# A change to a kernel

A Trainium2 kernel in Tile. Each change is traced through the code before it is run; then its result is given, and at the end why.

## The inputs

From the reference program:

~~~python
D_MODEL = 1024
BATCH = 1
SEQ = 2048
DEPTH = 1
GRID_W = 64
CTX_LEN = 256
D_MIX = D_MODEL
F_WIDTH = D_MIX // 4
N_FGROUPS = 4
FGROUP_DIM = F_WIDTH // N_FGROUPS
SSD_WIDTH = D_MIX - F_WIDTH
SSD_HEAD_DIM = 64
SSD_HEADS = SSD_WIDTH // SSD_HEAD_DIM
SSD_GROUPS = 4
HEADS_PER_GROUP = SSD_HEADS // SSD_GROUPS
D_STATE = 128
BC_WIDTH = SSD_GROUPS * D_STATE
CONV_DIM = SSD_WIDTH + 2 * BC_WIDTH
D_CONV = 7
CHUNK = 128
XBC_OFF = F_WIDTH + SSD_WIDTH
IN_WIDTH = XBC_OFF + CONV_DIM + 2 * SSD_HEADS
D_FF = -(-8 * D_MODEL // (3 * 256)) * 256
N_MOD = 6
EPS = 1e-6
kernel_name = 'fourier_ssd_hybrid_prefix_block'
_drawn_inputs = setup_inputs
def setup_inputs(seed: int = 0) -> dict:
    key = jax.random.key(seed)
    ks = jax.random.split(key, 24)
    nrm = lambda k, shape, fan_in: jax.random.normal(k, shape, jnp.float32) * fan_in ** -0.5
    gain = lambda k, n: 1.0 + 0.05 * jax.random.normal(k, (DEPTH, n), jnp.float32)
    dt0 = jnp.exp(jax.random.uniform(ks[10], (DEPTH, 2, SSD_HEADS), jnp.float32)
                  * (math.log(0.1) - math.log(0.001)) + math.log(0.001))
    return {
        'x': jax.random.normal(ks[0], (BATCH, SEQ, D_MODEL), jnp.float32),
        'c': jax.random.normal(ks[1], (BATCH, D_MODEL), jnp.float32),
        'ctx': jax.random.normal(ks[2], (BATCH, CTX_LEN, D_MODEL), jnp.float32),
        'c_ctx': jax.random.normal(ks[3], (D_MODEL,), jnp.float32),
        'w_ada': nrm(ks[4], (DEPTH, D_MODEL, N_MOD * D_MODEL), D_MODEL),
        'b_ada': 0.01 * jax.random.normal(ks[5], (DEPTH, N_MOD * D_MODEL), jnp.float32),
        'g_pre_mix': gain(ks[6], D_MODEL),
        'g_post_mix': gain(ks[7], D_MODEL),
        'g_pre_ffn': gain(ks[8], D_MODEL),
        'g_post_ffn': gain(ks[9], D_MODEL),
        'w_in': nrm(ks[11], (DEPTH, D_MODEL, IN_WIDTH), D_MODEL),
        'conv_w': nrm(ks[12], (DEPTH, CONV_DIM, D_CONV), D_CONV),
        'conv_b': 0.01 * jax.random.normal(ks[13], (DEPTH, CONV_DIM), jnp.float32),
        'dt_bias': dt0 + jnp.log(-jnp.expm1(-dt0)),
        'a_log': jnp.log(jax.random.uniform(ks[14], (DEPTH, 2, SSD_HEADS), jnp.float32, 1.0, 16.0)),
        'd_skip': 1.0 + 0.1 * jax.random.normal(ks[15], (DEPTH, SSD_HEADS), jnp.float32),
        'g_ssd': gain(ks[16], SSD_WIDTH),
        'w_out': nrm(ks[17], (DEPTH, D_MIX, D_MODEL), D_MIX),
        'w_gate': nrm(ks[18], (DEPTH, D_MODEL, D_FF), D_MODEL),
        'w_up': nrm(ks[19], (DEPTH, D_MODEL, D_FF), D_MODEL),
        'w_down': nrm(ks[20], (DEPTH, D_FF, D_MODEL), D_FF),
    }
def setup_inputs(seed=0):
    import zlib
    import numpy as np
    out = dict(_drawn_inputs(seed))
    spreads = {}
    factors = {'ctx': 5.439, 'c_ctx': 3.494, 'b_ada': 3.351, 'conv_b': 8.0, 'd_skip': 27.769}
    for name, (base, spread) in spreads.items():
        noise = np.random.default_rng([zlib.crc32(name.encode()), seed]).standard_normal(out[name].shape)
        drawn = base * np.exp(spread * noise) if base else spread * noise
        out[name] = __import__('jax').numpy.asarray(drawn.astype(out[name].dtype))
    for name, factor in factors.items():
        out[name] = (out[name] * factor).astype(out[name].dtype)
    return out
~~~

## The kernel

This version passes the check below. Parts that the changes do not touch are left out, as marked.

~~~python
import heapq
import math
from contextlib import ExitStack
from types import SimpleNamespace
import numpy as np
import concourse.bass as bass
import concourse.tile as tile
from concourse import mybir
from concourse._compat import with_exitstack
F32 = mybir.dt.float32
F32R = mybir.dt.float32r
BF16 = mybir.dt.bfloat16
# ... lines 13 to 17 left out
P = 128
D = 1024
KD = D // P
SEQ = 2048
CTX = 256
NCH = SEQ // P
# ... lines 24 to 27 left out
NH = 12
HD = 64
# ... lines 30 to 59 left out
class Pace:
# ... lines 61 to 79 left out
    def step(self, chain):
        self.t = chain.t
        wait = next(chain.gen, self)
        chain.done = wait is self
# ... lines 84 to 92 left out
    def drain(self, *chains):
        self.forced += 1
        for chain in chains:
            while not chain.done:
                issued = self.issued
                self.step(chain)
                if self.issued == issued and not chain.done and self.heap:
                    other = heapq.heappop(self.heap)[2]
                    if not other.done:
                        if other is not chain:
# ... lines 103 to 131 left out
def fourier_ssd_block(ctx, tc, a):
    nc = tc.nc
    pace = Pace()
    V, S, G, T = (Paced(e, n, pace) for e, n in
# ... lines 136 to 153 left out
    wp = ctx.enter_context(tc.tile_pool(name="wp", bufs=2))
    gs = ExitStack()
    cq = gs.enter_context(tc.tile_pool(name="cq", bufs=1))
    g_ = gs.enter_context(tc.tile_pool(name="g", bufs=2))
# ... lines 158 to 165 left out
    def act(slot, dt=F32R, shape=(P, KD, 512)):
# ... lines 167 to 170 left out
        raw = wp.tile(shape, F32, tag="raw", name="raw", bufs=4)
        dma(raw, src)
        return raw
    def wparts(raw, shape, engine=V, first=None, pool=wp, tags=("hi", "lo")):
# ... lines 175 to 177 left out
        engine.tensor_tensor(lo, raw, hi.bitcast(F32), op=ALU.subtract)
# ... lines 179 to 181 left out
    def rsqrt_steps(ssq, n, scale, out):
# ... lines 183 to 186 left out
        G.tensor_tensor(y, ms, mhalf[:, 0:n], op=ALU.pow)
# ... lines 188 to 194 left out
    def steps(gen, n=99):
        for _ in range(n):
            if next(gen, 0) == 0:
                return
# ... lines 199 to 209 left out
    def load_rows(pool, src, tags=("xt",) * 4):
        xt = []
        for t, rows in enumerate(src):
            xx = pool.tile([P, D], F32, tag=tags[t], name="xt", bufs=4 if tags[t] == "xt" else 2)
            dma(xx, rows)
            xt.append(xx)
        return xt
    def norm_steps(pool, xt, junk="v"):
        n = len(xt)
        ssq = pool.tile([P, 4], F32, tag="ssq", name="ssq")
        for t in range(n):
            jk = pool.tile([P, D], BF16, tag=junk, name="junk")
            S.activation(jk, xt[t], AF.Square, accum_out=ssq[:, t : t + 1])
            yield
        rs = []
        for _ in rsqrt_steps(ssq[:, 0:n], n, 1.0 / D, rs):
            yield
        for t in range(n):
            V.tensor_scalar(xt[t], xt[t], rs[0][:, t : t + 1], None, ALU.mult)
            yield
    def modulate_steps(pool, xt, hi, lo, scol, shcol, psum, tags=("v",), share=False, ks=range(KD)):
        n = len(xt)
        w = n * P
        for k in ks:
            ps = psum()
            for t in range(n):
                T.transpose(ps[:, t * P : (t + 1) * P], xt[t][:, k * P : (k + 1) * P], ident)
# ... lines 237 to 239 left out
            (G if share and k % 4 in (1, 2) else V).tensor_tensor(lo[:, k, 0:w], v[:, 0:w], hi[:, k, 0:w].bitcast(F32),
                                                        op=ALU.subtract)
# ... lines 242 to 270 left out
    def ada_load(half, kb):
        src = w_ada[kb * P : (kb + 1) * P, 0 : 2 * D].rearrange("p (q h c) -> h p q c", q=2, h=2)
# ... lines 273 to 295 left out
    mods_d = [scratch(f"mod{i}", [1, D]) for i in range(4)]
    def ada_steps():
        for i in range(4):
            acc = g_.tile([P, D], F32, tag="adacc", name="adacc", bufs=1)
            for kb in range(KD):
                wa = wp.tile([P, D], F32, tag="raw", name="adaw", bufs=4)
                dma(wa, w_ada[kb * P : (kb + 1) * P, (2 + i) * D : (3 + i) * D])
                yield 4.0
                while pace.window is False:
# ... lines 305 to 308 left out
                else:
                    S.activation(wa, wa, AF.Copy, scale=ccol[:, kb : kb + 1])
                    G.tensor_tensor(acc, acc, wa, op=ALU.add)
                yield 2.0
            br = wp.tile([1, D], F32, tag="raw", name="br", bufs=4)
            yield 2.0
            dma(br, a["b_ada"][:, (2 + i) * D : (3 + i) * D])
# ... lines 316 to 320 left out
            if i != 1:
                gr = wp.tile([1, D], F32, tag="raw", name="gr", bufs=4)
# ... lines 323 to 347 left out
    def project(w, acts, half=None, beside=None):
        ps = mm()
        for i, act_i in enumerate(acts):
            for k in range(KD):
# ... lines 352 to 354 left out
                if k == 5 and act_i[2] == 512:
                    pace.window = pace.window is not None
# ... lines 357 to 361 left out
    def dt_section(acts, sec):
# ... lines 363 to 396 left out
        V.tensor_tensor(z, u, z, op=ALU.mult)
        yield
        V.tensor_tensor(u, z, z, op=ALU.mult)
# ... lines 400 to 411 left out
        V.tensor_tensor(v3(da), v3(dt), b24(aneg), op=ALU.mult)
# ... lines 413 to 420 left out
        V.tensor_tensor(z, ps[:, n24 : 2 * n24], ac, op=ALU.subtract)
# ... lines 422 to 427 left out
        if sec < 2:
# ... lines 429 to 433 left out
            V.tensor_tensor(lda[:, c0 : c0 + nch, :].rearrange("p c h -> p (c h)"), u, ac, op=ALU.subtract)
# ... lines 435 to 441 left out
    def conv(ps, n, row, j, res):
# ... lines 443 to 451 left out
        for k in (2, 4, 1, 5, 0, 6):
# ... lines 453 to 455 left out
            while convs[0] is not u:
# ... lines 457 to 504 left out
    def weighted(ci, d, xt):
        xd = g_.tile([P, NH * HD], F32, tag="xd", name="xd", bufs=1)
        G.tensor_tensor(heads(xd), heads(xt), hb(scs[:, ci, d * NH : (d + 1) * NH]), op=ALU.mult)
        return xd
    def chunk_state(ci, d, xd, bt, h_prev, h, ahead=None):
        es = slice(d * NH, (d + 1) * NH)
        if h_prev is not None:
            G.tensor_tensor(heads(h), heads(h_prev), hb(hdec[:, ci, es]), op=ALU.mult)
        yield
        for hh in range(2):
# ... lines 515 to 520 left out
            if h_prev is None:
# ... lines 522 to 532 left out
    def load_tok(c):
        sec, i = (2, c - NCH) if c >= NCH else divmod(c, 8)
        xt = g_.tile([P, NH * HD], F32, tag="l_x", name="l_x")
        dma(xt, xtok_d[sec][i])
        bt = g_.tile([P, BB * P], F32, tag="l_b", name="l_b")
        dma(bt, btok_d[sec][i])
        return xt, bt
    def scan_steps(sec):
        if sec == 2:
            x0, b0 = load_tok(NCH)
            x1, b1 = load_tok(NCH + 1)
# ... lines 544 to 546 left out
            xd = yield from chunk_state(NCH, 0, xd, b0, None, hf, (NCH + 1, 0, x1))
            xd = yield from chunk_state(NCH + 1, 0, xd, b1, hf, hstate["f"], (NCH + 1, 1, x1))
# ... lines 549 to 572 left out
    def butterfly(dst, src, pool):
        s = pool[:, 0:2, :]
        d = pool[:, 2:4, :]
        G.tensor_tensor(d, src[:, 0:2, :], src[:, 2:4, :], op=ALU.subtract)
# ... lines 577 to 579 left out
        V.tensor_tensor(dst(2), s[:, 0, :], s[:, 1, :], op=ALU.subtract)
        re, im = slice(0, P), slice(P, 2 * P)
        V.tensor_tensor(dst(1)[:, re], d[:, 0, re], d[:, 1, im], op=ALU.add)
        V.tensor_tensor(dst(1)[:, im], d[:, 0, im], d[:, 1, re], op=ALU.subtract)
        V.tensor_tensor(dst(3)[:, re], d[:, 0, re], d[:, 1, im], op=ALU.subtract)
        V.tensor_tensor(dst(3)[:, im], d[:, 0, im], d[:, 1, re], op=ALU.add)
        yield
    def fourier_steps():
        tt = act("B", F32, (P, 4, 4, 256))
        wk = act("B", F32, (P, 4, 4, 256))
        for fb in range(2):
# ... lines 591 to 611 left out
                        turned.append((xx, tm, tn, math.sin(th)))
                    yield from spare()
                    for xx, tm, tn, ci in turned:
                        V.scalar_tensor_tensor(xx[:, 0:P], tn[:, P : 2 * P], -ci, tm[:, 0:P], ALU.mult, ALU.add)
                        V.scalar_tensor_tensor(xx[:, P : 2 * P], tn[:, 0:P], ci, tm[:, P : 2 * P], ALU.mult, ALU.add)
                    yield
            fo = wk[:, 0:2].rearrange("p a b c -> p (a b c)")
            fov = fo.rearrange("p (l q r) -> p r q l", q=4, r=4)
            for p in range(4):
                kf = g_.tile([P, 4, 2, P], F32, tag="xt", name="kf", bufs=4)
                dma(kf, a["k_f"][:, p])
                gg = g_.tile([P, 4, 256], F32, tag="xt", name="gg", bufs=4)
                yield from butterfly(lambda q: gg[:, q, :], tt[:, p], wk[:, 3])
                yield 0.3
                ps = bank()
                for q in range(4):
                    for i in range(2):
                        T.matmul(ps[:, q * P : (q + 1) * P], gg[:, q, i * P : (i + 1) * P], kf[:, q, i, :],
                                 start=i == 0, stop=i == 1)
                S.copy(fov[:, p], ps.rearrange("p (q l) -> p q l", q=4))
                yield
            put(fT_d[fb], fo)
    def group(kind, sec):
        return [(kind, j, sec) for j in range({"z": ZB, "u": 2, "x": XB, "B": BB, "C": CB}[kind])]
    c_, light = group("B", 2) + group("x", 2), group("z", 0)[4:] + group("u", 0)
    blocks = group("z", 0)[:4] + [("dt", 0, 2)]
    for i, blk in enumerate(light + group("B", 0)):
        blocks += c_[i : i + 1] + [blk]
    blocks += c_[8:]
    x_ = group("x", 0)
    blocks += x_[:5] + [("dt", 0, 0)] + x_[5:] + group("C", 0)
    u_, b_, x_, z_ = group("u", 1), group("B", 1), group("x", 1), group("z", 1)
    cl = group("C", 1)
    blocks += u_ + [("dt", 0, 1)] + b_ + x_
    blocks += [cl[0], z_[0], cl[1], z_[1], cl[2], cl[3]] + z_[2:]
    def modulated(sec, xt, slot, *how):
        s = 1 if sec == 2 else 0
        hi, lo = act(slot), act(slot)
        return (hi, lo, len(xt) * P), modulate_steps(g_, xt, hi, lo, scc[:, s, :], shc[:, s, :], *how)
    wraw, wq = {}, {}
    def want(bi):
        if bi < len(blocks) and blocks[bi][0] != "dt":
            kind, j, sec = blocks[bi]
            c0 = off[kind] + j * P
            wraw[bi] = wload(w_in[:, :, c0 : c0 + P], [P, KD, P])
    def split(bi, *engines, **where):
        if bi in wraw:
            wq[bi] = wparts(wraw.pop(bi), [P, KD, P], *engines, **where)
        yield
    PAIRS = ((3, 2), (1, 0))
    NJ = NF // 2
    GATE_UP = (w_gate, w_up)
    TOGETHER = ((0, 0), (0, NJ - 1), (1, 0))
    def sequence(p, j):
        if (p, j) in TOGETHER:
            return [(m, i) for i in (0, 4, 2, 1, 3, 6, 5) for m in range(2)]
        return [(m, i) for m in range(2) for i in range(7)]
    stream = [("a", p, j, m, i) for p in range(2) for j in range(NJ) for m, i in sequence(p, j)]
    stream += [("d", p, i, f, None) for p in range(2) for i in range(7) for f in range(NJ)]
    quads, sums, ready = {}, {}, {}
    pos = [0, 0]
    quarters, last_use = [], {}
    for n, (kind, p, j, m, i) in enumerate(stream):
        if kind == "a":
            for h in {0: (0,), 1: (0, 1), 2: (0,), 3: ()}.get(i, (1,)):
                if (j + NJ * p, m, h) not in last_use:
                    quarters.append((j + NJ * p, m, h))
                last_use[j + NJ * p, m, h] = n
    def quad_load():
        j, m, h = quarters[len(quads)]
        c = 256 * (j % NJ)
        quads[j, m, h] = wload(GATE_UP[m][:, 4 * h : 4 * h + 4, c : c + 256], [P, 4, 256])
    def quad(j, m, r, h):
# ... lines 685 to 707 stand in the diff
        if kind == "d":
            return down_parts(p, j, m)
        j += NJ * p
        src = weight_block(j, m, i)
        w = wp.tile([P, 2, 4, P], F32R, tag=("hi", "lo")[pos[1] % 2], name="wa")
        S.copy(w[:, 0], src)
        V.tensor_tensor(w[:, 1], src, w[:, 0].bitcast(F32), op=ALU.subtract)
        while len(quads) < len(quarters) and last_use[quarters[len(quads) - 4]] <= pos[1]:
            quad_load()
        return w
    ORDER = ((1, 2, 6, 7, 4, 5, 3), (1, 6, 7, 4, 5, 3, 2))
    PIECE = {1: 0, 2: 1, 4: 2, 5: 3, 6: 4, 7: 5, 3: 6}
    SHARE = (("A", (11, 0), (11, 1)), ("A", (21, 0), (21, 1)), ("q", (11, 2), (22, 2)), ("B", (21, 2), (12, 2)),
             ("C", (12, 0), (12, 1)), ("B", (22, 0), (22, 1))), \
            (("C", (11, 0), (11, 1)), ("A", (12, 0), (12, 1)), ("B", (11, 2), (12, 2)), ("A", (22, 0), (22, 1)),
             ("q", (22, 2), (21, 2)), ("B", (21, 0), (21, 1)))
    wblock = {}
    def qslot(shape, dt=F32):
        return ff.p3.tile(list(shape), dt, tag="q", name="slot")
    def down_load(p, blk, g):
        tag, *share = next(e for e in SHARE[p] if (blk, g) in e)
        if (p, share[0]) not in wblock:
            shape = (P, 2, 4, 512)
            place = qslot(shape) if tag == "q" else act(tag, F32, shape)
            for e in range(2):
                wblock[p, share[e]] = place[:, e]
        n = min(4, NJ - 4 * g)
        k, c = blk // 10 - 1, blk % 10 - 1
        dma(wblock[p, (blk, g)][:, 0:n], w_down[:, k, 4 * g : 4 * g + n, c * 512 : (c + 1) * 512])
    hraw, hpos = {}, [0, 0]
    def hidden_loads(ahead):
        while hpos[0] < min(hpos[1] + ahead + 1, 14 * ((NJ + 1) // 2)):
            pi, f2 = divmod(hpos[0], (NJ + 1) // 2)
            p, i = divmod(pi, 7)
            n = min(2, NJ - 2 * f2)
            raw = wp.tile([P, 2, 512], F32, tag="raw", name="hraw", bufs=4)
            dma(raw[:, 0:n], hgate_d[p][f2][:, 0:n, PIECE[ORDER[p][i]]])
            hraw[pi, f2] = raw
            hpos[0] += 1
    def down_parts(p, i, f):
        hpos[1] = (7 * p + i) * ((NJ + 1) // 2) + f // 2
        hidden_loads(3 if f % 2 == 0 else 2)
        def block(b):
            return wblock[p, (b, f // 4)][:, f % 4]
        def temp():
            return ta[0].tile([P, 512], F32, tag="ws", name="wt", bufs=4)
        def sub(engine, out, x, y):
            engine.tensor_tensor(out, x, y, op=ALU.subtract)
            return out
        i_ = ORDER[p][i]
        if i_ in (1, 5):
            src = block(11)
        elif i_ in (2, 3):
            src = block({2: 21, 3: 22}[i_])
        elif i_ == 6:
            sub(G, block(11), block(12), block(11))
            src = sub(V, temp(), block(22), block(11))
        elif i_ == 7:
            src = sub(G, temp(), block(22), block(12))
        else:
            src = sub(G, temp(), block(11), block(22))
            V.tensor_tensor(src, src, block(21), op=ALU.add)
        w = wp.tile([P, 2, 512], F32R, tag=("hi", "lo")[pos[1] % 2], name="wd")
        S.copy(w[:, 0], src)
        sub(V, w[:, 1], src, w[:, 0].bitcast(F32))
        raw = hraw[7 * p + i, f // 2][:, f % 2]
        tag, bufs = (("xt", 2), ("sg", 3))[pos[1] // 2 % 2]
        h = ta[0].tile([P, 2, 512], F32R, tag=tag, name="hd", bufs=bufs)
        S.copy(h[:, 0], raw)
        sub(V, h[:, 1], raw, h[:, 0].bitcast(F32))
        return w, h
    def fetch(n):
        while pos[1] < min(pos[0] + n, len(stream)):
# ... lines 781 to 786 left out
    x2_d = [scratch(f"x2{c}", [P, D]) for c in range(NCH)]
# ... lines 788 to 790 left out
    def chunk_loads(c, fourier=True):
        ch = SimpleNamespace(c=c)
        s, i = divmod(c, 8)
        cs = slice(i * P, (i + 1) * P)
        ch.xt, ch.bt = load_tok(c)
        ch.hf = g_.tile([P, NH * HD], F32, tag="lh", name="l_h", bufs=1)
        dma(ch.hf, hin_d[c])
        ch.bT = g_.tile([P, BB, P], F32, tag="v", name="l_bT")
        dma(ch.bT, bT_d[s].rearrange("g n q -> n g q")[:, :, cs])
        ch.cT = g_.tile([P, CB, P], F32, tag="l_cT", name="l_cT")
        dma(ch.cT, cT_d[s].rearrange("g n q -> n g q")[:, :, cs])
        off = g_.tile([P, D], F32, tag="u", name="off")
        ch.off = off[:, 0 : NH * HD]
        ch.fch = off[:, NH * HD :].rearrange("p (j q) -> p j q", j=2)
# ... lines 805 to 813 left out
        ch.sz = g_.tile([P, ZB, P], F32, tag="tok", name="l_sz")
# ... lines 815 to 819 left out
    def decay_loads(ch):
        s, i = divmod(ch.c, 8)
        av = acs_d[s][i * 24 : (i + 1) * 24].rearrange("(d h) q -> d h q", d=2)
        ch.ab = []
        for g in range(NG):
            ab = g_.tile([P, 2, HPG, P], F32, tag="xt", name="ab", bufs=4)
# ... lines 826 to 828 left out
    def fourier_split(ch):
        ch.yh = wp.tile([P, KD, P], F32R, tag="hi", name="yh")
        ch.yl = wp.tile([P, KD, P], F32R, tag="lo", name="yl")
        S.copy(ch.yh[:, 0:2, :], ch.fch)
        G.tensor_tensor(ch.yl[:, 0:2, :], ch.fch, ch.yh[:, 0:2, :].bitcast(F32), op=ALU.subtract)
    def state_prep(ch):
        ch.h = hs["b"]
        if ch.c > 0:
            ch.xd = weighted(ch.c, 1, ch.xt)
            hs["b"] = new_h()
            G.tensor_tensor(heads(hs["b"]), heads(ch.h), hb(hdec[:, ch.c, NH:]), op=ALU.mult)
# ... lines 840 to 844 left out
        ch.sc = g_.tile([P, NG, P], F32, tag="sc", name="sc")
        S.copy(ch.sc.rearrange("p g q -> p (g q)"), ps)
        dg = g_.tile([P, NG, P], F32, tag="v", name="dg")
        ch.ds = g_.tile([P, NG], F32, tag="ds", name="ds")
# ... lines 849 to 852 left out
        ch.offb = g_.tile([P, NH * HD], F32, tag="adacc", name="offb", bufs=1)
# ... lines 854 to 882 left out
    def skip_terms(ch):
        dq = g_.tile([P, NH], F32, tag="dq", name="dq")
        V.tensor_tensor(dq.rearrange("p (g r) -> p g r", r=HPG), dtb1[:, ch.c, :].rearrange("p (g r) -> p g r", r=HPG),
                        ch.ds.unsqueeze(2).to_broadcast([P, NG, HPG]), op=ALU.mult)
        V.tensor_tensor(dq, dq, dsk, op=ALU.add)
        yield
        xq = g_.tile([P, NH * HD], F32, tag="xd", name="xq", bufs=1)
        G.tensor_tensor(heads(xq), heads(ch.xt), hb(dq), op=ALU.mult)
        yield
        V.tensor_tensor(ch.offb, ch.offb, xq, op=ALU.add)
        yield
    def decay_shift(ch, g):
        for d in range(2):
            for r in range(HPG):
                e = d * NH + g * HPG + r
                S.activation(ch.ab[g][:, d, r, :], ch.ab[g][:, d, r, :], AF.Identity, bias=lda[:, ch.c, e : e + 1])
    def decay_pick(ch, g):
        w = ch.ab[g][:, 1]
        V.copy_predicated(w, tri[0].bitcast(I32).unsqueeze(1).to_broadcast([P, HPG, P]), ch.ab[g][:, 0])
        S.activation(w, w, AF.Exp)
    def decay_scores(ch, g):
        w = ch.ab[g][:, 1]
        V.tensor_tensor(w, w, ch.sc[:, g, :].unsqueeze(1).to_broadcast([P, HPG, P]), op=ALU.mult)
    def weights(ch):
        decay_shift(ch, 0)
        yield
        for g in range(NG):
            if g + 1 < NG:
                decay_shift(ch, g + 1)
            decay_pick(ch, g)
            yield
            if g > 0:
                decay_scores(ch, g - 1)
                yield
        decay_scores(ch, NG - 1)
        yield
    def outputs_mm(ch):
        ch.yT = pair().rearrange("p a b -> p (a b)")
        for o in (ch.off, ch.offb):
            for j in range(XB):
                T.matmul(ch.yT[:, j * P : (j + 1) * P], o[:, j * P : (j + 1) * P], ident,
                         start=o is ch.off and j % 4 == 0, stop=False, is_transpose=True)
        for h in range(NH):
            T.matmul(ch.yT[(h % 2) * HD : (h % 2 + 1) * HD, (h // 2) * P : (h // 2 + 1) * P],
                     ch.xt[:, h * HD : (h + 1) * HD], ch.ab[h // HPG][:, 1, h % HPG, :],
                     start=False, stop=h in (6, 7, NH - 2, NH - 1))
    def gate(ch):
        ch.yg = g_.tile([P, ZB, P], F32, tag="acc", name="yg")
        V.tensor_tensor(ch.yg.rearrange("p j q -> p (j q)"), ch.yT[:, 0 : ZB * P],
                        ch.sz.rearrange("p j q -> p (j q)"), op=ALU.mult)
        S.copy(ch.yh[:, 2:, :], ch.yg)
    def gate_split(ch):
        V.tensor_tensor(ch.yl[:, 2:, :], ch.yg, ch.yh[:, 2:, :].bitcast(F32), op=ALU.subtract)
        ch.sq = ch.off.rearrange("p (j q) -> p j q", j=ZB)
        S.activation(ch.sq, ch.yg, AF.Square)
    def square_sums(ch):
        sq = ch.sq
        V.tensor_tensor(sq[:, 0:3], sq[:, 0:3], sq[:, 3:6], op=ALU.add)
        V.tensor_tensor(sq[:, 0], sq[:, 0], sq[:, 1], op=ALU.add)
        V.tensor_tensor(sq[:, 0], sq[:, 0], sq[:, 2], op=ALU.add)
    def out_mm(ps, ch, ks, n, of=None):
        of = of or ks
        for k in ks:
            for j, (a_, w_) in enumerate(((ch.yh, wo_hi[n]), (ch.yl, wo_hi[n]), (ch.yh, wo_lo[n]))):
                T.matmul(ps[:, n, :], a_[:, k, :], w_[:, k, :], start=k == of[0] and j == 0,
                         stop=k == of[-1] and j == 2)
    def fourier_mm(ch):
        ch.pf = mm()
        for n in range(2):
            out_mm(ch.pf, ch, (0, 1), n)
    def fourier_out(ch):
        if ch.c > 0:
            ch.o = wp.tile([P, D], F32, tag="raw", name="o", bufs=4)
        S.copy(ch.o, ch.pf.rearrange("p a b -> p (a b)"))
    def group_norm(ch):
        ps = bank()
        T.matmul(ps[:, 0:1], ch.sq[:, 0], ones[:, 0:1], start=True, stop=True)
        ch.r1 = []
        return rsqrt_steps(ps[:, 0:1], 1, 1.0 / (NH * HD), ch.r1)
    def mix_out(ch, pool=g_, tag="v"):
        V.scalar_tensor_tensor(ch.o, ch.py.rearrange("p a b -> p (a b)"), ch.r1[0], ch.o, ALU.mult, ALU.add)
        jk = pool.tile([P, D], BF16, tag=tag, name="jk", bufs=2 if pool is g_ else 4)
        sq = sm.tile([P, 1], F32, tag="sq1", name="sq1", bufs=2)
        S.activation(jk, ch.o, AF.Square, accum_out=sq)
        ch.r2 = []
        return rsqrt_steps(sq, 1, 1.0 / D, ch.r2)
    def mix_scale(ch):
        V.scalar_tensor_tensor(ch.o, ch.o, ch.r2[0], hs["gmix"], ALU.mult, ALU.mult)
    def residual_load(ch):
        if ch.c > 0:
            ch.xr = wp.tile([P, D], F32, tag="raw", name="xr", bufs=4) if ch.c > 2 else g_.tile([P, D], F32, tag="acc", name="xr")
        dma(ch.xr, x_d[ch.c * P : (ch.c + 1) * P, :])
    def residual(ch, engine):
        engine.tensor_tensor(ch.xr, ch.xr, ch.o, op=ALU.add)
        dma(x2_d[ch.c], ch.xr)
    def tile_norm(t, pair, xf, pool, tag, bufs):
        r, q = divmod(t, 4)
        xn = pool.tile([P, D], F32, tag=tag, name="xn", bufs=bufs)
        dma(xn, x2_d[4 * pair[r] + 3 - q])
        sq = sm.tile([P, 1], F32, tag="sq2", name="sq2", bufs=2)
        jk = xf[r][:, :, (3 - q) * P : (4 - q) * P]
        yield
        S.activation(jk, xn.rearrange("p (k q) -> p k q", k=KD), AF.Square, accum_out=sq)
        yield
        rs = rsqrt_cols(sq, 1, 1.0 / D)
        yield
        V.tensor_scalar(xn, xn, rs, None, ALU.mult)
        normed[t] = xn
    def tile_modulate(t, xn, xf, psum, n):
        r, q = divmod(t, 4)
        out = xf[r][:, :, (3 - q) * P : (4 - q) * P]
        for kk in range(0, KD, n):
            ps = psum()
            for k in range(n):
                T.transpose(ps[:, k * P : (k + 1) * P], xn[:, (kk + k) * P : (kk + k + 1) * P], ident)
            yield
            for k in range(n):
                S.activation(out[:, kk + k, :], ps[:, k * P : (k + 1) * P], AF.Identity,
                             bias=mcol[:, kk + k : kk + k + 1], scale=mcol[:, 8 + kk + k : 9 + kk + k])
    normed, third = {}, []
    def third_sum(xf, t):
        if t > 3:
            x = xf[1][:, :, (7 - t) * P : (8 - t) * P]
            V.tensor_tensor(x[:, 0:4], x[:, 4:8], x[:, 0:4], op=ALU.subtract)
    def norms():
        for t in sorted(prep):
            steps(prep[t], 1)
    EARLY = 4
    TILE_AT = (13, 12, 10, 9, 7, 6, 4, 3)
    prep = {}
    last_sz = []
    def chunk_front(ch):
        state_prep(ch)
        yield 2.0
        steps(scores(ch))
        yield
        yield from state_terms(ch)
        yield
        yield from skip_terms(ch)
    def chunk_step(c, ch, nx, pv):
        if nx:
            state_prep(nx)
        outputs_mm(ch)
        if nx:
            decay_loads(nx)
            gate_load(nx)
        r2 = mix_out(pv) if pv else idle
        w = st = sk = score = idle
        if nx:
            score = scores(nx)
            next(score)
            w, st, sk = weights(nx), state_terms(nx), skip_terms(nx)
        gate(ch)
        steps(score)
        gate_split(ch)
        steps(r2)
        if third:
            third_sum(xf, third.pop())
# ... lines 1041 to 1049 left out
        if pv:
            mix_scale(pv)
            residual(pv, G)
# ... lines 1053 to 1058 left out
        ch.py = mm()
# ... lines 1060 to 1081 left out
            prep[t] = tile_norm(t, PAIRS[0], xf, *((wp, "raw", 4) if t % 2 else (g_, "acc", 2)))
            next(prep[t])
        out_mm(ch.py, ch, range(2 + EARLY, KD), 1, range(2, KD))
    def last_step(ch, pv):
# ... lines 1086 to 1088 left out
        r2 = mix_out(pv)
        square_sums(ch)
        steps(r2)
        mix_scale(pv)
        residual(pv, V)
# ... lines 1094 to 1097 left out
        ch.py = mm()
# ... lines 1099 to 1102 left out
        raw = wp.tile([P, 2, 512], F32, tag="raw", name="wo", bufs=4)
        dma(raw, w_out[2 * kp * P : 2 * (kp + 1) * P, n * 512 : (n + 1) * 512].rearrange("(k p) c -> p k c", p=P))
        return raw
    def load_wo(n, slot):
        wo_hi.append(act(slot))
        wo_lo.append(act(slot))
        for kp in range(KD // 2):
            raw = wo_raw.pop(0) if n else wo_load(n, kp)
            for kk in range(2):
# ... lines 1112 to 1114 left out
                V.scalar_tensor_tensor(wo_lo[n][:, k, :], raw[:, kk, :], g, wo_hi[n][:, k, :].bitcast(F32),
                                       ALU.mult, ALU.subtract)
# ... lines 1117 to 1123 left out
    def post_mix_rows():
        hs["gmix"] = g_.tile([P, D], F32, tag="dtp", name="gmix", bufs=1)
# ... lines 1126 to 1144 left out
    with tc.manual_schedule(engines=ordered):
# ... lines 1146 to 1158 left out
        for k in range(KD):
# ... lines 1160 to 1167 left out
            if k in (1, 5):
                steps(split(k // 5, G))
# ... lines 1170 to 1184 left out
        def modulate0(k):
# ... lines 1186 to 1188 left out
            (G if k % 2 else V).tensor_tensor(lo0[:, k], v, hi0[:, k].bitcast(F32), op=ALU.subtract)
        pz = [mm(), mm()]
        nm1, nm2 = norm_steps(g_, xt1, "sc"), norm_steps(g_, xt2, "sc")
        for bi in first:
            for k in range(4):
# ... lines 1194 to 1196 left out
                if q in (3, 5):
                    steps(split(q // 2 + 1, (V, G)[q // 4], pool=g_, tags=("u", "acc")))
# ... lines 1199 to 1236 left out
        for bi in first:
            for k in range(KD):
                if bi == 0:
                    steps(nm2, 3)
                if bi == 1:
                    steps(m02, 1)
                    if k == 1:
                        S.copy(w48[:, :, 0:24], dtraw)
                        V.tensor_tensor(w48[:, :, 24:48], dtraw, w48[:, :, 0:24].bitcast(F32), op=ALU.subtract)
# ... lines 1246 to 1254 left out
        nblk = len(blocks)
        plain = [bi for bi in range(nblk) if blocks[bi][0] != "dt"]
# ... lines 1257 to 1260 left out
        def section_chain(i, slot_free):
            xt = load_rows(g_, section_rows(1, i))
            yield 7.0
            yield from norm_steps(g_, xt, "sc")
# ... lines 1265 to 1267 left out
            chain = [pace.start(modulate_steps(g_, xt, hi, lo, scc[:, 0, :], shc[:, 0, :], bank, ("v",), True, range(o, KD, 2)))
# ... lines 1269 to 1274 left out
        def settled(kinds, sec):
            return all(b in chains and chains[b].done for b in range(2, nblk) if blocks[b][0] in kinds and blocks[b][2] == sec)
        def finish_block(bi, ps):
            kind, j, sec = blocks[bi]
            live = [chains[b] for b in plain if b in chains and not chains[b].done and (blocks[b][2] == 2) == (sec == 2)]
            pace.drain(*live[:-1])
            two = after(bi, 2)
            brief = two < nblk and any(blocks[b][2] == 2 for b in (after(bi, 1), two))
            splits[two] = pace.start(split(two, *((V, V) if brief and blocks[two][2] != 2 else (V,) if brief else (G,))))
# ... lines 1284 to 1292 left out
        first1 = min(b for b in plain if blocks[b][2] == 1)
        bi = 4
        while bi < nblk:
            kind, j, sec = blocks[bi]
            if kind == "dt":
                pace.drain(*[chains[b] for b in chains if blocks[b][0] == "dt"])
# ... lines 1299 to 1314 left out
                want(after(bi, 3))
                pz = [mm(), mm()]
                pace.drain(splits[b1])
                for i, b in ((0, bi), (0, b1), (1, bi), (1, b1)):
                    if i == 1 and b == bi:
                        pace.drain(prep1[1])
                    for k in range(KD):
                        project_step(pz[b - bi], wq[b], acts[1][i], i, k)
                        pace.due()
                    if i == 1:
                        finish_block(b, pz[b - bi])
                fnet = pace.start(when(lambda: settled("u", 1), fourier_steps()))
                bi += 2
                continue
            if bi == plain[-3]:
                pace.window = None
                pace.drain(ada)
                pace.drain(*[chains[b] for b in chains if blocks[b][0] != "z"], scan[1])
                begin_outputs()
                pend.append(chunk_loads(NCH - 1, False))
                front = pace.start(chunk_front(pend[0]), 5.0)
                wts = pace.start(when(lambda: fnet.done, late_steps()), 1.0)
            if bi == plain[-2]:
                pace.hurry = True
            if bi == plain[-1]:
                pace.due()
                pace.drain(fnet, front, wts)
                pace.drain(*late)
                wo1 = load_wo(1, "C")
            if after(bi, 1) == first1:
                ps = project(wq.pop(bi), acts[sec], lambda: begun.update({1: True}))
            elif bi == plain[-1]:
                ps = project(wq.pop(bi), acts[sec], beside=wo1)
            else:
                ps = project(wq.pop(bi), acts[sec])
            finish_block(bi, ps)
            if kind == "x" and j == XB - 1:
                scan[sec] = pace.start(when(lambda sec=sec: settled("xB", sec), scan_steps(sec)), 8.0)
            bi += 1
        fourier_split(pend[0])
        pace.window = None
        pace.drain(chains[plain[-1]], chains[plain[-2]])
        wo_rest.append(wo1)
        post_mix_rows()
        xf = [act("A", F32) for _ in range(2)]
        ch, pv = pend[0], None
        gate_load(ch)
        nx = chunk_loads(NCH - 2)
        ff = SimpleNamespace()
        def feed_forward(ch, r1):
            gs.close()
            ff.p3 = ctx.enter_context(tc.tile_pool(name="p3", bufs=3, reuse_waits="tile"))
            ta.append(ctx.enter_context(tc.tile_pool(name="ta", bufs=2, reuse_waits="tile")))
            ff.x = xs0 = Blocks(xf)
            xs0.parts(0)
            fetch(1)
            steps(r1)
            xs0.parts(4)
            rows = ff.p3.tile([P, 4, D], F32, tag="q", name="rows")
            hs["gmix"], ch.xr, ch.o = (rows[:, i] for i in range(3))
            dma(hs["gmix"], mods_d[0].rearrange("a d -> (a d)").partition_broadcast(P))
            residual_load(ch)
            fourier_out(ch)
            quad_load()
            fetch(2)
        hgate_d = [[scratch(f"hg{p}{j}", [P, 2, 7, 512]) for j in range((NJ + 1) // 2)] for p in range(2)]
        def slot(i):
            tag = "qBBCqqC"[i]
            if tag == "q":
                return ff.p3.tile([P, 2, 4, 512], F32R, tag="q", name="slot")
            return act(tag, F32R, (P, 2, 4, 512))
        def mbank(tag):
            return ff.pac.tile([P, 512], F32, tag=tag, name="m" + tag, bufs=1)
# ... lines 1388 to 1402 stand in the diff
                V.tensor_tensor(sl[:, 1], src, sl[:, 0].bitcast(F32), op=ALU.subtract)
        def gate_up(p, blocks, step, last):
            late = idle
            for j in range(NJ):
                together = (p, j) in TOGETHER
                if together:
                    step(99)
                bb = mm()
                b1 = [bb[:, m, :] for m in range(2)]
                sg = None
                st = [SimpleNamespace(b={}) for _ in range(2)]
                for m, i in sequence(p, j):
                    s = st[m]
                    if i in (1, 2, 3):
                        s.b[i] = mbank(({1: "m2", 2: "m0", 3: "m2"}, {1: "t", 2: "m1", 3: "t"})[m][i] if together else f"m{i - 1}")
                    ps = b1[m] if i in (0, 4) else s.b[{5: 2, 6: 3}.get(i, i)]
                    w, x = next_w(), blocks.slots[i]
                    for k in range(4):
                        for n, (wi, xi) in enumerate(((0, 0), (0, 1), (1, 0))):
                            T.matmul(ps, w[:, wi, k, :], x[:, xi, k, :], start=i < 4 and k == 0 and n == 0,
                                     stop=k == 3 and n == 2, skip_group_check=i > 3)
                    if i in (3, 4) and m == 0 and sg is None:
                        sg = [ta[0].tile([P, 2, 512], F32, tag="sg", name="sg", bufs=3) for _ in range(2)]
                    if i == 0:
                        s.u2 = ta[0].tile([P, 512], F32, tag="u", name="u2", bufs=4)
                        S.copy(s.u2, ps)
                    elif i in (1, 2):
                        if i == 1:
                            V.tensor_tensor(s.u2, s.u2, ps, op=ALU.add)
                        if 1 in s.b and 2 in s.b:
                            s.u3 = ta[0].tile([P, 512], F32, tag="u", name="u3", bufs=4)
                            V.tensor_tensor(s.u3, s.u2, s.b[2], op=ALU.add)
                    else:
                        part = {4: (0, 0), 6: (0, 1), 5: (1, 0), 3: (1, 1)}[i]
                        out = sg[part[0]][:, part[1]] if sg else None
                        if i == 4:
                            if m == 0:
                                S.activation(out, ps, AF.Silu)
                            else:
                                V.tensor_tensor(out, out, ps, op=ALU.mult)
                        else:
                            u = s.u3 if i == 3 else s.u2
                            if m == 0:
                                V.tensor_tensor(out, u, ps, op=ALU.add)
                                S.activation(out, out, AF.Silu)
                            else:
                                if together:
                                    c = s.u3 if i == 6 else u
                                else:
                                    c = u if i != 5 else ta[0].tile([P, 512], F32, tag="u", name="c", bufs=4)
                                V.tensor_tensor(c, u, ps, op=ALU.add)
                                (V if together or i == 6 else G).tensor_tensor(out, out, c, op=ALU.mult)
                    if j == NJ - 1 and m == 1:
                        last(i)
                    if (m, i) == (0, 2):
                        steps(late)
                    step()
                    yield
                late = hidden(p, j, sg, j == NJ - 1)
                next(late)
            steps(late)
        def hidden(p, j, sg, last):
            (a11, a21), (a12, a22) = ((sg[r][:, 0], sg[r][:, 1]) for r in range(2))
            s = ta[0].tile([P, 4, 512], F32, tag="hs", name="hs", bufs=1)
            e = V if last else G
            e.tensor_tensor(s[:, 0], a21, a22, op=ALU.add)
            e.tensor_tensor(s[:, 1], s[:, 0], a11, op=ALU.subtract)
            G.tensor_tensor(s[:, 2], a11, a21, op=ALU.subtract)
            G.tensor_tensor(s[:, 3], a12, s[:, 1], op=ALU.subtract)
            yield 1
            out = hgate_d[p][j // 2][:, j % 2]
            dma(out[:, 1:3], sg[1])
            dma(out[:, 0], a11)
            dma(out[:, 3:7], s)
        for c in range(NCH - 1, 0, -1):
            chunk_step(c, ch, nx, pv)
            if c == 1:
                quad_load()
                quad_load()
            pv, ch, nx = ch, nx, chunk_loads(c - 2) if c > 1 else None
        last_step(ch, pv)
        pv = ch
        pxs.close()
        pas = ExitStack()
        ff.pac = pas.enter_context(tc.tile_pool(name="pac", bufs=1, space=PSUM, reuse_waits="tile"))
        xs0 = ff.x
        def prepare():
            for t in range(8):
                for _ in tile_norm(t, PAIRS[1], xf1, ta[0], "xt", 2):
                    yield
                yield
                for _ in tile_modulate(t, normed.pop(t), xf1, lambda: mbank("t"), 4):
                    pass
                yield
                third_sum(xf1, t)
        pre = [idle]
# ... lines 1499 to 1504 stand in the diff
                hidden_loads(1)
            if i in (2, 4):
                down_load(0, (11, 21)[i // 4], 2)
        run = gate_up(0, xs0, beside, last0)
# ... lines 1509 to 1527 stand in the diff
    steps(run, 999)
    xs_step = [0]
    def early(n=2):
        xs_step[0] += n == 2
        if xs_step[0] in (85, 95, 105, 115):
            down_load(0, *((11, 0), (11, 1), (21, 0), (21, 1))[(xs_step[0] - 85) // 10])
    steps(gate_up(1, xs1, early, last1), 999)
    pas.close()
    pms.close()
    pb = ctx.enter_context(tc.tile_pool(name="pb", bufs=8, space=PSUM, reuse_waits="tile"))
    gffn = [ta[0].tile([P, 512], F32, tag="u", name="gffn", bufs=4) for _ in range(2)]
    for n in range(2):
        dma(gffn[n], mods_d[3][:, n * 512 : (n + 1) * 512].rearrange("a d -> (a d)").partition_broadcast(P))
    half = [slice(0, 512), slice(512, D)]
    def squares(src, sq, t, n):
        jk = ta[0].tile([P, 512], BF16, tag="u", name="jk", bufs=4)
        S.activation(jk, src, AF.Square, accum_out=sq[:, t, n : n + 1])
    def rows_load(p, r):
        ff.x2 = act("C", F32, (P, 4, D))
        b = PAIRS[p][r]
        for t in range(4):
            dma(ff.x2[:, t], x2_d[4 * b + t])
    def finish(p, r, o, sq):
        ss = ta[0].tile([P, 4], F32, tag="fss", name="fss", bufs=2)
        V.tensor_tensor(ss, sq[:, :, 0], sq[:, :, 1], op=ALU.add)
        rs = []
        for _ in rsqrt_steps(ss, 4, 1.0 / D, rs):
            yield
        for t in range(4):
            for n in range(2):
                oh = o[:, t, half[n]]
                V.scalar_tensor_tensor(oh, oh, rs[0][:, t : t + 1], gffn[n], ALU.mult, ALU.mult)
                G.tensor_tensor(oh, oh, ff.x2[:, t, half[n]], op=ALU.add)
                yield
        b = PAIRS[p][r]
        dma(out_d[4 * b * P : 4 * (b + 1) * P, :].rearrange("(t p) d -> p t d", p=P), o)
    def finish_last(p, o, sq, acc):
        b = PAIRS[p][0]
        for t in range(4):
            sq1 = ta[0].tile([P, 1], F32, tag="fsq1", name="fsq1", bufs=4)
            jk = ta[0].tile([P, 512], BF16, tag="u", name="jk", bufs=4)
            S.activation(jk, acc[t], AF.Square, accum_out=sq1)
            ss = ta[0].tile([P, 1], F32, tag="fss1", name="fss1", bufs=4)
            V.tensor_tensor(ss, sq[:, t, 1:2], sq1, op=ALU.add)
            rq = []
            run = rsqrt_steps(ss, 1, 1.0 / D, rq)
            steps(run, 1)
            y = wp.tile([P, D], F32, tag="raw", name="y", bufs=4)
            V.tensor_tensor(y[:, half[0]], acc[t], gffn[0], op=ALU.mult)
            steps(run)
            rows = out_d[(4 * b + t) * P : (4 * b + t + 1) * P, :]
            for n in (1, 0):
                yh, oh, x2 = y[:, half[n]], (o[:, t, half[1]] if n else y[:, half[0]]), ff.x2[:, t, half[n]]
                if t < 2 or (t == 2 and n):
                    S.activation(yh, oh, AF.Copy, scale=rq[0])
                    G.tensor_tensor(yh, yh, x2, op=ALU.add)
                else:
                    V.scalar_tensor_tensor(yh, oh, rq[0], x2, ALU.mult, ALU.add)
                if t > 1:
                    dma(rows[:, half[n]], yh)
            if t < 2:
                dma(rows, y)
    def schedule(p):
        at = {}
        if p == 0:
            at = {(0, 2): (0, 12, 0), (0, 5): (0, 12, 1), (0, 8): (0, 22, 0), (1, 1): (0, 22, 1), (1, 4): (0, 12, 2), (1, 7): (0, 22, 2),
                  (4, 2): (1, 11, 0), (4, 6): (1, 11, 1), (5, 2): (1, 12, 0), (5, 6): (1, 12, 1), (5, 9): (1, 11, 2),
                  (6, 0): (1, 12, 2), (6, 3): (1, 22, 0), (6, 7): (1, 22, 1)}
            rows = {(5, 4): 1, (6, 10): 0}
        else:
            at = {(0, 3): (1, 22, 2), (1, 0): (1, 21, 2), (1, 3): (1, 21, 0), (1, 6): (1, 21, 1)}
            rows = {(4, 4): 1, (6, 2): 0}
        return at, rows
    def down(p, prev):
        at, rows = schedule(p)
        order = ORDER[p]
        run = prev
        for pos_, i in enumerate(order):
# ... lines 1606 to 1614 left out
            while f < NJ:
# ... lines 1616 to 1622 left out
                for ff_ in range(f, f + m):
                    if (pos_, ff_) in at:
                        down_load(*at[pos_, ff_])
                    steps(run, 2)
# ... lines 1627 to 1629 left out
            steps(run)
            run = idle
            if i == 1:
                ff.o1 = qslot((P, 4, D))
                sq1, sq2 = (ta[0].tile([P, 4, 2], F32, tag="fsq", name="fsq", bufs=3) for _ in range(2))
            if i == 7:
                ff.o2 = qslot((P, 4, D))
# ... lines 1637 to 1663 left out
            if i == 5:
                run = finish(p, 1, ff.o2, sq2)
# ... lines 1666 to 1671 left out
def kernel(**inputs):
# ... lines 1673 to 1681 left out
    args["out"] = nc.dram_tensor("out_0_dram", (1, SEQ, D), F32, kind="ExternalOutput").ap()
# ... lines 1683 to 1686 left out
~~~

## The check

Each version is built for the chip and then run in the instruction-level simulator with its race detector on. The run must end, and the outputs must be finite and agree with the reference within bounds. A version can fail by a data race, a semaphore race, a deadlock, NaN or inf, wrong values, a read of memory that it has not written, or a refusal by the build. The simulator fills memory that was never written with NaN and refuses most reads of bytes that still belong to an earlier tile. Tile gives a tile its slot at its first write; tiles of one tag take their slots in the order in which the code first writes them, while other ready work may be reordered; a deadlock over slots is found when the kernel is built.

## Change 1, to the kernel above

~~~diff
--- before.py
+++ after.py
@@ -685,23 +685,24 @@
         return quads[j, m, h][:, :, r * P : (r + 1) * P]
     def weight_block(j, m, i):
         key = j, m
+        e = V if j == 0 else G
         if i == 0:
             return quad(j, m, 0, 0)
         if i in (4, 5):
             return quad(j, m, i - 4, 1)
         if i == 1:
             s1, s2 = (ta[0].tile([P, 4, P], F32, tag="ws", name="ws", bufs=4) for _ in range(2))
-            G.tensor_tensor(s1, quad(j, m, 1, 0), quad(j, m, 1, 1), op=ALU.add)
-            G.tensor_tensor(s2, s1, quad(j, m, 0, 0), op=ALU.subtract)
+            e.tensor_tensor(s1, quad(j, m, 1, 0), quad(j, m, 1, 1), op=ALU.add)
+            e.tensor_tensor(s2, s1, quad(j, m, 0, 0), op=ALU.subtract)
             sums[key] = s1, s2
         if i in (1, 3):
             return sums[key][i == 1]
         if i == 2:
             s = ta[0].tile([P, 4, P], F32, tag="ws", name="ws", bufs=4)
-            G.tensor_tensor(s, quad(j, m, 0, 0), quad(j, m, 1, 0), op=ALU.subtract)
+            e.tensor_tensor(s, quad(j, m, 0, 0), quad(j, m, 1, 0), op=ALU.subtract)
         else:
             s = sums.pop(key)[1]
-            G.tensor_tensor(s, quad(j, m, 0, 1), s, op=ALU.subtract)
+            e.tensor_tensor(s, quad(j, m, 0, 1), s, op=ALU.subtract)
         return s
     ta = []
     def make(kind, p, j, m, i):
@@ -1388,15 +1389,19 @@
         class Blocks:
             def __init__(self, xf):
                 self.xf, self.slots = xf, {}
-            def parts(self, i):
+            def blocks(self):
                 x1, x2 = self.xf
-                b11, b21, b12, b22 = x1[:, 0:4], x1[:, 4:8], x2[:, 0:4], x2[:, 4:8]
+                return x1[:, 0:4], x1[:, 4:8], x2[:, 0:4], x2[:, 4:8]
+            def sum(self, i):
+                b11, b21, b12, b22 = self.blocks()
                 if i == 1:
                     V.tensor_tensor(b11, b11, b12, op=ALU.add)
                 elif i == 3:
                     V.tensor_tensor(b12, b22, b11, op=ALU.subtract)
                 elif i == 5:
                     V.tensor_tensor(b21, b21, b11, op=ALU.subtract)
+            def parts(self, i):
+                b11, b21, b12, b22 = self.blocks()
                 src = {0: b11, 1: b11, 2: b12, 3: b12, 4: b21, 5: b21, 6: b22}[i]
                 sl = self.slots[i] = slot(i)
                 S.copy(sl[:, 0], src)
@@ -1499,6 +1504,7 @@
         def beside(n=2):
             steps(pre[0], n)
         def last0(i):
+            xs1.sum(i)
             xs1.parts(i)
         def last1(i):
             if i == 0:
@@ -1509,19 +1515,25 @@
         steps(run, 1)
         xs0.parts(2)
         steps(run, 1)
+        xs0.sum(1)
+        steps(run, 2)
         xs0.parts(1)
-        steps(run, 3)
+        xs0.sum(3)
+        steps(run, 1)
         xs0.parts(3)
+        steps(run, 2)
+        xs0.parts(6)
+        steps(run, 1)
+        xs0.sum(5)
+        steps(run, 1)
+        xs0.parts(5)
         steps(run, 1)
         r2 = mix_out(pv, ta[0], "u")
         steps(run, 1)
-        xs0.parts(6)
         steps(r2)
         steps(run, 1)
         mix_scale(pv)
         residual(pv, V)
-        steps(run, 1)
-        xs0.parts(5)
     xf1 = [act("A", F32) for _ in range(2)]
     xs1 = Blocks(xf1)
     pre[0] = prepare()
~~~

### Trace

1. Hunks in order.
 - `weight_block`: a new name `e = V if j == 0 else G`. Four add/subtract forms move from G to V for one value of `j`. Tag "ws" of `ta[0]` (4 buffers) and the quads (tag "raw") are touched.
 - `Blocks`: `parts(i)` is divided into `blocks()`, `sum(i)` (in-place V sums on the two `xf` tiles) and `parts(i)` (slot and hi/lo split).
 - `last0`: `xs1.sum(i)` goes before `xs1.parts(i)`.
 - Start of the feed-forward: the order of sums, parts, `steps(run, …)`, `mix_out`, `mix_scale` and `residual` changes. Slots of tags "q", "B", "C" are touched.

2. `e`. `make` does `j += NJ * p` before `weight_block(j, m, i)`, so `j == 0` means only p=0, the first j. The operands are F32 SBUF tiles `[P, 4, P]` at partition 0, so both inputs start in one quadrant, which the Trainium skill asks of a VectorE operation with two SBUF inputs. `V.tensor_tensor` is legal there, and `e` is set before each use.

3. Can the "ws" tiles jam V? The sequence for (0,0) is `(0, 4, 2, 1, 3, 6, 5)` with m inside. The writes of "ws" are: s for (0,2), s for (1,2), s1 and s2 for (0,1), then s1 and s2 for (1,1), then (0,6), (1,6).
 - Tile 5, s1 of (1,1), takes the buffer of (0,2). Its readers are the `S.copy` and the V subtract in `make`, both written earlier.
 - Tile 6 takes the buffer of (1,2) in the same way.
 - Tile 7, s for (0,6), takes s1 of (0,1), whose last reader is the `make` of (0,3), which comes earlier.
 - Tile 8, s for (1,6), takes s2 of (0,1), read by `e.tensor_tensor(s, quad(j, m, 0, 1), s, …)` of (0,6), earlier as well.
 Every release precedes its claim in code order, so the move to V closes for the ws tag.

4. Values of the `Blocks` split. New order: parts(0) and parts(4) in `feed_forward`, then parts(2), sum(1), parts(1), sum(3), parts(3), parts(6), sum(5), parts(5).
 - sum(1) writes b11 after parts(0) has read it, and only reads b12.
 - sum(3) writes b12 = b22 − b11 after parts(2) has read b12; b11 is already the sum.
 - sum(5) writes b21 after parts(4) has read it.
 - parts(6) reads b22, which nothing writes.
 The numbers are those of the old code. Tile orders the accesses to `xf`. In `last0` the pair `sum(i)`, `parts(i)` equals the old `parts(i)`; `sum` does nothing for 0, 2, 4, 6.

5. Are the slots there when `blocks.slots[i]` is looked up? `gate_up` yields None, and `next(gen, 0) == 0` is false for None, so n steps are n items. Items: 1 (0,0), 2 (1,0), 3 (0,4), 4 (1,4), 5 (0,2), 6 (1,2), 7 (0,1), 8 (1,1), 9 (0,3), 10 (1,3), 11 (0,6), 12 (1,6), 13 (0,5), 14 (1,5).
 New run: item 1; parts(2); item 2; sum(1); items 3, 4; parts(1), sum(3); item 5; parts(3); items 6, 7; parts(6); item 8; sum(5); item 9; parts(5); item 10; `mix_out`; item 11; `steps(r2)`; item 12; `mix_scale`, `residual`.
 Slot 2 precedes item 5, slot 1 precedes item 7, slot 3 item 9, slot 6 item 11, slot 5 item 13. No key is missing.

6. Tags of the slots: `"qBBCqqC"[i]`. B is written in the order 2, 1, and C in the order 3, 6, as before. For q the order is slot 0, slot 4, `rows`, slot 5. The pool is `tile_pool(name="p3", bufs=3, …)` and the q calls give no `bufs`, so there are three buffers. Slot 5 is the fourth q tile. Which of the three is free for it?
 - Slots 0 and 4 are `blocks.slots[0]` and `[4]`. Matmuls read them for each j up to NJ−1, so they live through the whole pass.
 - `rows` is what remains. `hs["gmix"], ch.xr, ch.o = (rows[:, i] for i in range(3))`.
 So slot 5 must have the buffer of `rows`, after its last access.

7. When is that last access? `feed_forward(ch, r1)` takes the chunk of the last step; its call is on lines left out, but after `last_step(ch, pv)` stands `pv = ch`, and with c = 0 `residual_load` and `fourier_out` do not replace `ch.xr` and `ch.o`. Accesses of `rows` still to come:
 - `mix_out(pv, ta[0], "u")`: V writes `ch.o`, S reads it with Square.
 - `mix_scale(pv)`: V reads `ch.o` and `hs["gmix"]`.
 - `residual(pv, V)`: V writes `ch.xr`, and a DMA stores it to `x2_d[0]`.
 In the old text `xs0.parts(5)` came after `residual(pv, V)`, so all of these stood ahead of slot 5's first write. In the new text `xs0.parts(5)` comes after item 9, and `mix_out` after item 10. All of them now stand behind it.

8. Following the queues. `xs0.parts(5)` gives `S.copy(sl[:, 0], src)`, the first write of slot 5, which waits for the release of `rows`. Next, `V.tensor_tensor(sl[:, 1], src, sl[:, 0].bitcast(F32), …)` on V reads what that copy writes. Behind it on V stands the `scalar_tensor_tensor` of `mix_out`, and behind the copy on S stands the Square.
 The release of `rows` needs this V operation, the Square, `mix_scale` and the `residual` store. On in-order streams: copy waits for release, release waits for V and S instructions, and these wait behind the copy and its dependant. That is a cycle through S alone, and another through V.

9. Could a reordering save it? The code is under `with tc.manual_schedule(engines=ordered)`; the contents of `ordered` are left out. If S and V were both free to reorder, the copy could be held while `mix_out` runs, since items 10 to 12 use slots 3 and 6 only. A manual schedule over named engines with S and V at the heart of the kernel makes that unlikely. The Trainium skill states ScalarE and VectorE queues are strict FIFO, so the chip itself would not step past the blocked copy.

10. Remaining places. Moving `mix_out` past item 10 touches `ta[0]` tag "u" (4 buffers, shared with `u2`, `u3`): the order of claims changes from after item 6 to after item 10. By item 10, u2 and u3 of both m exist, four tiles, and `jk` is a fifth claim. It needs u2 of m=0, whose last reader is item 11 (i=6) or item 13 (i=5): for i=6, m=0, `u = s.u2`, and for i=5 also `s.u2`. Both come after `jk` is written. So `jk`, an S write, waits for V work of item 13, and that V work stands behind `mix_scale`, which needs this Square's sum. In the old text `jk` stood after item 6, with only the two u2 tiles and the u3 tiles still to come, and was released at once. This is a second cycle of the same kind.

11. Weighing. Values, operands and lookups hold. Two slot claims were moved ahead of the releases they need: slot 5 of tag "q" before the last uses of `rows`, and `jk` of tag "u" while all four buffers are held by u2 and u3. The q claim is met first in code order. The forecast is a deadlock over slots, found at the build; the remaining chance lies in the unseen `ordered`.

Verdict before the run: it deadlocks (chance of passing: 4 in 100).

### Result

The version deadlocked.

~~~text
DeadlockException: Deadlock detected!
Tile xn_9617 (needed by I-9618, InstDMACopy from kernel.py::982) is waiting for a slot of tag 'xt' of pool 'ta' (bufs=2); all of that tag's slots are held by xn_9458, xn_9529.
Tile raw_9371 (needed by I-9372, InstDMACopy from kernel.py::172) is waiting for a slot of tag 'raw' (without tag= or offset=, a tile's tag is its name) of pool 'wp' (bufs=4); all of that tag's slots are held by raw_9083, raw_9144, raw_9242, raw_9269.
Tile slot_9364 (needed by I-9365, InstTensorCopy from kernel.py::113) is waiting for a slot of tag 'q' of pool 'p3' (bufs=3); all of that tag's slots are held by rows_9140, slot_9127, slot_9137.
If the tiles on a line above must be live at the same time, raise bufs= for their tag or give some of them another tag.
  line 1695, in kernel: with tile.TileContext(nc) as tc:
~~~

## Trying a fix

Steps 7 and 8 found it: `slot_9364`, an `InstTensorCopy` for tag 'q' of `p3` (bufs=3), is slot 5, waiting for `rows_9140`, whose `mix_out`, `mix_scale` and `residual` stand behind it. Step 10's `jk` claim of tag "u" needs curing too.

~~~diff
--- before.py
+++ after.py
@@ -1522,12 +1522,12 @@
         steps(run, 1)
         xs0.parts(3)
-        steps(run, 2)
+        steps(run, 1)
+        r2 = mix_out(pv, ta[0], "u")
+        steps(run, 1)
         xs0.parts(6)
         steps(run, 1)
         xs0.sum(5)
         steps(run, 1)
-        xs0.parts(5)
         steps(run, 1)
-        r2 = mix_out(pv, ta[0], "u")
         steps(run, 1)
         steps(r2)
@@ -1535,4 +1535,5 @@
         mix_scale(pv)
         residual(pv, V)
+        xs0.parts(5)
     xf1 = [act("A", F32) for _ in range(2)]
     xs1 = Blocks(xf1)
~~~

Slot 5 is now claimed after the last access of `rows`, and still before item 13 looks it up. `mix_out` after item 6 makes `jk` the third claim of tag "u"; the fifth, `u3` of m=1, can take its buffer once the Square ends. `sum(5)` stays early, and `prepare` starts after `parts(5)` has read `xf`. The step counts are kept. The left-out fetch depth and a race hidden by the deadlock remain as risks, both small. Chance of passing: 87 in 100.

The patched version passed the check.

The run confirms that the two moves, of `xs0.parts(5)` and of `mix_out`, together cure the fault for the check; the patched version was not run on a chip. It gives up the early `parts(5)` and the later place of `mix_out`. "Step 10's `jk` claim of tag "u" needs curing too" is false: `u3` of m=0 is last read at item 9. By the code, moving `xs0.parts(5)` alone would mend it, which no run tested.

## Why change 1 failed

The deciding rule comes from the message and from the section on the check: a tile takes its slot at its first write, tiles of one tag are first written in code order, and a tile waits while all slots of its tag are held. In the passing kernel `xs0.parts(5)` stood after `residual(pv, V)`, which protected it. The waits for 'xt' and 'raw' are likely followers.

On a chip. The build stops while the instructions are being ordered, so no program exists and nothing reaches a chip.

The trace in hindsight. The forecast was right, and steps 6 to 8 decided it. Steps 3 and 10 are false in part, though the 'q' cycle does not rest on them. Step 3 counts eight "ws" tiles where the code claims six: for i=6, `s = sums.pop(key)[1]` is written in place and no new tile is taken. Its conclusion for the "ws" tag holds. Step 9 rested on the left-out `ordered`; the result settles that doubt, since no reordering saved the build. Step 10's second cycle is not there, and step 11's count of two bad claims falls with it. u2 and u3 of both m do make four "u" tiles by item 8, and `jk` is the fifth. But u3 of m=0 has its last reader at item 9 (`u = s.u3 if i == 3 else s.u2`), so its buffer can be released ahead of `jk`, which is written after item 10, and `jk` need not wait for u2 of m=0. The message names no "u" tile.

To carry over. When a change moves a tile's first write earlier on in-order engines, count the tag's live tiles at the new place and check that the last use of the tile to be replaced still stands ahead of it in the code or, if it comes later, that neither that use nor anything it needs waits behind the moved write.
